# A change to a kernel

A Trainium2 kernel in Tile. Each change is traced through the code before it is run; then its result is given, and at the end why.

## The inputs

From the reference program:

~~~python
D_MODEL = 1024
BATCH = 1
SEQ = 256
DEPTH = 4
N_MIXERS = 3
D_FF = 2816
EPS = 1e-6
GDN_HEADS = 8
GDN_DK = 128
GDN_DV = 128
GDN_CONV = 4
GDN_CHUNK = 64
SC_WIDTH = 3
NSA_HEADS = 16
NSA_KV_HEADS = 4
NSA_GROUP = NSA_HEADS // NSA_KV_HEADS
NSA_DH = 64
CMP_BLOCK = 32
CMP_STRIDE = 16
CMP_HIDDEN = 256
SLC_BLOCK = 64
SLC_TOPK = 16
N_LOCAL = 2
WINDOW = 512
NSA_Q_BLOCK = 32
ROPE_THETA = 10000.0
NEG = -1e30
FORCE = 1e9
N_GDN = (DEPTH + 2) // 3
N_SC = (DEPTH + 1) // 3
N_NSA = DEPTH // 3
kernel_name = "hybrid_gdn_shortconv_nsa_macaron"
~~~

The reference program's inputs, by name, type and shape:

~~~text
x: float32 [1, 256, 1024]
positions: int32 [1, 256]
ffn_norm: float32 [4, 2, 1024]
ffn_w_gate_up: float32 [4, 2, 1024, 5632]
ffn_w_down: float32 [4, 2, 2816, 1024]
mixer_norm: float32 [4, 1024]
gdn_w_in: float32 [2, 1024, 4112]
gdn_conv_w: float32 [2, 4, 3072]
gdn_A_log: float32 [2, 8]
gdn_dt_bias: float32 [2, 8]
gdn_out_norm: float32 [2, 128]
gdn_w_out: float32 [2, 1024, 1024]
sc_w_in: float32 [1, 1024, 3072]
sc_conv_w: float32 [1, 3, 1024]
sc_w_out: float32 [1, 1024, 1024]
nsa_w_in: float32 [1, 1024, 2608]
nsa_q_norm: float32 [1, 64]
nsa_k_norm: float32 [1, 3, 64]
nsa_cmp_pe: float32 [1, 2, 32, 64]
nsa_cmp_w1: float32 [1, 2, 2048, 256]
nsa_cmp_b1: float32 [1, 2, 256]
nsa_cmp_w2: float32 [1, 2, 256, 64]
nsa_cmp_b2: float32 [1, 2, 64]
nsa_w_out: float32 [1, 1024, 1024]
~~~

## The kernel

This version passes the check below. Parts that the changes do not touch are left out, as marked.

~~~python
from contextlib import ExitStack
import concourse.bass as bass
import concourse.tile as tile
from concourse import mybir
from concourse._compat import with_exitstack
F32 = mybir.dt.float32
F32R = mybir.dt.float32r
BF16 = mybir.dt.bfloat16
I32 = mybir.dt.int32
AF = mybir.ActivationFunctionType
OP = mybir.AluOpType
AX = mybir.AxisListType
D = 1024
S = 256
DFF = 2816
KT = D // 128
FT = DFF // 128
EPS = 1e-6
ROPE_THETA = 10000.0
PI, TWO_PI = 3.1415925, 6.283185307179586
TWO_PI_PARTS = (6.28125, 0.0019350051879882812, 3.0199159819e-07)
ROUND = 12582912.0
GELU = 0.7978845608028654
class Weights:
    ROOM, LOADS = 6, 4
    def __init__(self, tc, ctx):
        self.nc = tc.nc
        self.raw_pool = ctx.enter_context(tc.tile_pool(name="raw", bufs=self.LOADS))
        self.part_pool = ctx.enter_context(tc.tile_pool(name="parts", bufs=self.ROOM))
        self.srcs, self.halves, self.last, self.kept = [], [], {}, set()
        self.raw, self.parts = {}, {}
        self.loaded = self.high = self.low = self.retired = self.freed = 0
    def add(self, srcs, halves):
        first, piece = len(self.srcs), len(self.halves) // 2
        self.srcs += srcs
        for n, view in halves:
            self.last[first + n] = len(self.halves)
            self.halves.append((first + n, view))
        return list(range(piece, len(self.halves) // 2))
    def keep(self, srcs):
        first = len(self.srcs)
        self.srcs += srcs
        self.kept.update(range(first, len(self.srcs)))
        return list(range(first, len(self.srcs)))
    def plain(self, c):
        return self.raw[c]
    def release(self, c):
        self.kept.remove(c)
        self.last[c] = -1
        self.free()
    def free(self):
        while self.freed < self.loaded and self.freed not in self.kept and self.last[self.freed] < self.low:
            self.freed += 1
        self.load()
    @staticmethod
    def view(t, dims):
        n = 1
        for d in dims:
            n *= d
        names = "abc"[:len(dims)]
        return t[:, :n].rearrange(f"p ({' '.join(names)}) -> p {' '.join(names)}", **dict(zip(names, dims)))
    def load(self):
        while self.loaded < min(self.freed + self.LOADS, len(self.srcs)):
            src = self.srcs[self.loaded]
            raw = self.view(self.raw_pool.tile([128, 2048], F32, name="raw"), src.shape[1:])
            if len(src.shape) == 4:
                for b in range(src.shape[2]):
                    self.nc.sync.dma_start(raw[:, :, b], src[:, :, b])
            else:
                self.nc.sync.dma_start(raw, src)
            self.raw[self.loaded] = raw
            self.loaded += 1
    def half(self, g):
        c, view = self.halves[g]
        return view(self.raw[c])
    def hi(self):
        g = self.high
        if g >= len(self.halves) or g >= self.retired + self.ROOM or self.halves[g][0] >= self.loaded:
            return
        raw = self.half(g)
        self.parts[g] = [self.view(self.part_pool.tile([128, 1024], F32R, name=x), raw.shape[1:])
                         for x in ("whi", "wlo")]
        self.nc.scalar.activation(self.parts[g][0], raw, AF.Copy)
        self.high += 1
    def lo(self, engine=None):
        g = self.low
        if g >= self.high:
            return
        (engine or self.nc.vector).tensor_sub(self.parts[g][1], self.half(g), self.parts[g][0])
        self.low += 1
        self.free()
    def ahead(self, i):
        while self.high < min(2 * i + 2, len(self.halves), self.retired + self.ROOM):
            before = self.high
            self.hi()
            self.lo()
            if self.high == before:
                break
        while self.low < self.high:
            self.lo()
    def use(self, i):
        assert 2 * i + 2 <= min(len(self.halves), self.retired + self.ROOM)
        self.ahead(i)
        assert self.low >= 2 * i + 2
    def retire(self, i):
        self.retired = 2 * i + 2
    def part(self, i, k):
        n = self.parts[2 * i][0].shape[1]
        return [x[:, k % n] for x in self.parts[2 * i + k // n]]
@with_exitstack
def kernel_body(ctx, tc, plan, a, out):
    nc = tc.nc
    ctx.enter_context(tc.manual_schedule())
    const = ctx.enter_context(tc.tile_pool(name="const", bufs=1))
    big = ctx.enter_context(tc.tile_pool(name="big", bufs=1))
    work = ctx.enter_context(tc.tile_pool(name="work", bufs=2))
    psum = ctx.enter_context(tc.tile_pool(name="psum", bufs=1, space=bass.MemoryType.PSUM))
    W = Weights(tc, ctx)
    def bank(tag="acc"):
        return psum.tile([128, 512], F32, name=tag, tag=tag, bufs=4)
    def mid():
        return bank("mid")
    def b8(dt, name, shape=(KT, S)):
        return big.tile([128, *shape], dt, name=name, tag="b8", bufs=10)
    def t2(name, shape=(2, S), dt=F32):
        return work.tile([128, *shape], dt, name=name, tag="t2", bufs=8)
    def add_pairs(w):
        w = w.rearrange("(k p) (t n) -> p k t n", p=128, t=2)
        ids = []
        for c in range(0, w.shape[3], 256):
            ids += W.add([w[:, h:h + 4, :, c:c + 256] for h in (0, 4)],
                         [(h, lambda r, s=s: r[:, :, :, s * 128:(s + 1) * 128]) for s in range(2) for h in range(2)])
        return ids
    def add_rows(w, rows):
        w = w.rearrange("(k p) n -> p k n", p=128)
        ids = []
        for c in range(0, rows // 128, 2):
            ids += W.add([w[:, c:c + 2]], [(0, lambda r, s=s: r[:, s:s + 1]) for s in range(2)])
        return ids
    def add_cols(w, c0, n):
        w = w.rearrange("(k p) n -> p k n", p=128)
        ids = []
        for c in range(c0, c0 + n, 512):
            ids += W.add([w[:, h:h + 4, c:c + 512] for h in (0, 4)],
                         [(h, lambda r, s=s: r[:, :, s * 256:(s + 1) * 256]) for s in range(2) for h in range(2)])
        return ids
    def add_wide(w, c):
        w = w.rearrange("(k p) n -> p k n", p=128)
        return W.add([w[:, h:h + 4, c:c + 512] for h in (0, 4)],
                     [(h, lambda r, s=s: r[:, 2 * s:2 * s + 2]) for h in range(2) for s in range(2)])
    steps = []
    for kind, layer, i in plan:
        if kind == "ffn":
            steps.append((add_pairs(a["ffn_w_gate_up"][layer, i]), add_rows(a["ffn_w_down"][layer, i], DFF)))
        if kind == "gdn":
            w = a["gdn_w_in"][i]
            steps.append((add_pairs(w[:, :2 * D]), add_pairs(w[:, 2 * D:4 * D]), add_rows(a["gdn_w_out"][i], D)))
        if kind == "nsa":
            w = a["nsa_w_in"][i]
            w1 = a["nsa_cmp_w1"][i].rearrange("s (h m p) n -> s h p m n", h=2, p=128)
            steps.append((add_wide(w, 1536), add_cols(w, 1024, 512), add_wide(w, 2048), W.keep([w1[0, 0], w1[0, 1]]),
                          add_wide(w, 0), W.keep([w1[1, 0], w1[1, 1]]), add_wide(w, 512),
                          add_rows(a["nsa_w_out"][i], D)))
        if kind == "sc":
            w = a["sc_w_in"][i]
            steps.append((add_pairs(w[:, D:]), add_cols(w, 0, D), add_rows(a["sc_w_out"][i], D)))
    W.load()
    ij = const.tile([128, 128], I32, name="ij")
    nc.gpsimd.iota(ij, pattern=[[1, 128]], base=0, channel_multiplier=-1)
    ident = const.tile([128, 128], F32, name="ident")
    nc.vector.tensor_scalar(ident, ij, 0.0, None, op0=OP.is_equal)
    ones = const.tile([128, 128], F32, name="ones")
    nc.vector.memset(ones, 1.0)
    neghalf = const.tile([128, 16], F32, name="neghalf")
    nc.vector.memset(neghalf, -0.5)
    x = const.tile([128, KT, S], F32, name="x")
# ... lines 177 to 181 left out
    p = bank()
    nc.tensor.transpose(p[:, :96], norm_rows, ident[:96, :96])
    norms = const.tile([128, 96], F32, name="norms")
    nc.vector.tensor_copy(norms, p[:, :96])
# ... lines 186 to 194 left out
    def norm_start():
        n = Normed()
        n.hi, n.lo = b8(F32R, "xhi"), b8(F32R, "xlo")
        n.sq = b8(F32, "sq")
        return n
    def norm_hi(n, k, col):
        for kk in (k, k + 1):
            nc.scalar.activation(n.hi[:, kk], x[:, kk], AF.Copy, scale=norms[:, col + kk:col + kk + 1])
        nc.scalar.activation(n.sq[:, k:k + 2], x[:, k:k + 2], AF.Square)
    def norm_lo(n, k, col):
        for kk in (k, k + 1):
            nc.vector.scalar_tensor_tensor(n.lo[:, kk], x[:, kk], norms[:, col + kk:col + kk + 1], n.hi[:, kk],
                                           op0=OP.mult, op1=OP.subtract)
    def norm_squares(n):
        for m in (4, 2, 1):
            nc.vector.tensor_add(n.sq[:, :m], n.sq[:, :m], n.sq[:, m:2 * m])
    def norm_sums(n):
        p = bank()
        for t in range(2):
            nc.tensor.matmul(p[:, t:t + 1], n.sq[:, 0, t * 128:(t + 1) * 128], ones[:, :1], start=True, stop=True)
        n.r = work.tile([128, 2], F32, name="rcol")
        nc.vector.tensor_scalar(n.r, p[:, :2], 1.0 / D, EPS, op0=OP.mult, op1=OP.add)
        nc.gpsimd.tensor_tensor(n.r, n.r, neghalf[:, :2], op=OP.pow)
    def norm_rows(n):
        dg = t2("dg", (2, 128))
        for t in range(2):
            nc.vector.tensor_scalar(dg[:, t], ident, n.r[:, t:t + 1], None, op0=OP.mult)
        p = bank()[:, :S]
        nc.tensor.matmul(p, ones, dg, start=True, stop=True)
        W.lo()
        n.rb = work.tile([128, S], F32, name="rb")
        nc.vector.tensor_copy(n.rb, p)
    def mm3(o, w, x, first, last):
        nc.tensor.matmul(o, w[0], x[0], start=first, stop=False, skip_group_check=True)
        nc.tensor.matmul(o, w[0], x[1], start=False, stop=False, skip_group_check=True)
        nc.tensor.matmul(o, w[1], x[0], start=False, stop=last, skip_group_check=True)
    def pair(tag="acc"):
        return bank(tag).rearrange("p (s t) -> p s t", s=2)
    def rest(steps):
        while True:
            try:
                next(steps)
            except StopIteration as end:
                return end.value
    def add_rows_steps(pieces, inputs, ktiles, scale, next_col):
        outs = [pair("mid") for _ in range(4)]
        nn = None
# ... lines 242 to 268 left out
    def add_rows_out(*args):
        return rest(add_rows_steps(*args))
    def two_cols(j, acc, ks, n):
        for k in ks:
            hi, lo = W.part(j, k)
            if len(hi.shape) == 2:
                hi, lo = (v.rearrange("p (s c) -> p s c", s=2) for v in (hi, lo))
            for s in range(2):
                mm3(acc[:, s], (hi[:, s], lo[:, s]), (n.hi[:, k], n.lo[:, k]), k == 0 and s == 0, k == KT - 1)
    def dense(j, n, between=None):
        acc = pair()
        W.use(j)
        two_cols(j, acc, range(4), n)
        if between:
            between()
        two_cols(j, acc, range(4, KT), n)
        W.retire(j)
        return acc
    def two_first(pieces, n):
        accs = [dense(pieces[0], n), pair()]
        W.use(pieces[1])
# ... lines 290 to 300 left out
        return accs
    def ffn(pieces, n, next_col, loads):
        gu, dn = pieces
        hh, hl = [], []
# ... lines 305 to 323 left out
        accs = two_first(gu, n)
# ... lines 325 to 332 left out
    sc_taps = const.tile([128, 24], F32, name="sc_taps")
    def sc_consts():
        sc_rows = t2("sc_rows", (128,))[:24]
        nc.gpsimd.dma_start(sc_rows, a["sc_conv_w"].rearrange("l w (k p) -> (l w k) p", p=128))
        p = bank()
        nc.tensor.transpose(p[:, :24], sc_rows, ident[:24, :24])
        nc.vector.tensor_copy(sc_taps, p[:, :24])
    def sc(pieces, n, next_col):
        cx, bs, outs = pieces
# ... lines 342 to 359 left out
        accs = two_first(cx, n)
        rb2 = work.tile([128, S], F32, name="rb2", bufs=1)
# ... lines 362 to 379 left out
    G = Gdn()
    dram = ctx.enter_context(tc.tile_pool(name="dram", bufs=1, space=bass.MemoryType.DRAM))
    def small(name, shape, dt=F32):
        return work.tile([128, *shape], dt, name=name, bufs=1)
    def gdn_masks():
# ... lines 385 to 389 left out
        def shifted(src, n, f):
            nc.vector.tensor_scalar(i, src, n, None, op0=OP.logical_shift_right)
            nc.vector.tensor_copy(f, i)
            nc.vector.tensor_scalar(o, i, 1, None, op0=OP.bitwise_and)
        def before(n, name):
            p, c, d = (ff[:, q] for q in range(3))
            m = const.tile([128, 128], F32, name=name)
            shifted(ic, n, c)
            shifted(ip, n, p)
            nc.vector.tensor_copy(m, o)
            nc.vector.tensor_sub(d, p, c)
            nc.vector.scalar_tensor_tensor(m, d, 1.0, m, op0=OP.is_equal, op1=OP.mult)
            return m, p
        G.half = const.tile([128, 8], F32, name="half")
        nc.vector.memset(G.half, 0.5)
        G.m1, p = before(5, "gm1")
        i32 = t2("i32", (8, 32), I32)
        nc.gpsimd.iota(i32, pattern=[[-4, 8], [1, 32]], base=0, channel_multiplier=0)
        G.eye32 = const.tile([128, 8, 32], F32, name="eye32")
        nc.vector.tensor_copy(G.eye32, i32)
        nc.vector.tensor_scalar(G.eye32, G.eye32, p[:, :1], None, op0=OP.is_equal)
        G.m2, _ = before(6, "gm2")
        G.tri = const.tile([128, 128], F32, name="tri")
        nc.vector.tensor_scalar(G.tri, ij, 0.0, None, op0=OP.is_ge)
        if not hasattr(G, "identb"):
            G.identb = const.tile([128, 128], BF16, name="identb")
            nc.vector.tensor_copy(G.identb, ident)
        G.neg = const.tile([128, 2, 128], BF16, name="trineg")
# ... lines 418 to 493 left out
    def converted(k, engine=None):
        if k in (1, 3):
            W.hi()
        if k == 4:
            W.lo(engine)
        if k == 6:
            W.lo()
    def tiles(j, n, engine=None):
        acc = pair()
        W.use(j)
        for k in range(KT):
            if k:
                yield
            two_cols(j, acc, [k], n)
            converted(k, engine)
        W.retire(j)
        return [acc]
    class Dense:
        def __init__(self, work):
            self.tails, self.done = [], 0
            self.steps, self.finished = self.run(work), False
        def run(self, work):
            for products, tail in work:
                acc = yield from products
                self.tails.append(tail(acc))
                yield
            self.finished = True
        def pump(self):
            self.tails = [t for t in self.tails if next(t, self) is not self]
        def fill(self, steps):
            for _ in range(steps):
                next(self.steps, None)
                self.done += 1
                self.pump()
        def until(self, step):
            self.fill(max(0, step - self.done))
        def meet(self, condition):
            while not condition():
                self.fill(1)
            print("met", self.done)
        def products(self):
            for _ in self.steps:
                self.done += 1
                self.pump()
    def l2(name, shape=(2, S), dt=F32):
        return work.tile([128, *shape], dt, name=name, tag="l2", bufs=5)
    def wait(steps):
        for _ in range(steps):
            yield
    def conv_silu(t, taps, tiles, o):
        for s, m in enumerate(tiles):
            nc.scalar.activation(o[:, s], t[:, s], AF.Copy, scale=taps[:, 72 + m:73 + m])
        yield from wait(2)
        for s, m in enumerate(tiles):
            for j in (1, 2, 3):
                c = (3 - j) * 24 + m
                nc.vector.scalar_tensor_tensor(o[:, s, j:], t[:, s, :S - j], taps[:, c:c + 1], o[:, s, j:],
                                               op0=OP.mult, op1=OP.add)
        yield from wait(4)
        nc.scalar.activation(t, o, AF.Tanh, scale=0.5)
        yield from wait(2)
        nc.vector.scalar_tensor_tensor(o, t, 1.0, o, op0=OP.add, op1=OP.mult)
    def four(tag="mid"):
        return bank(tag).rearrange("p (x c) -> p x c", x=4)
    def gdn(pieces, n, next_col, g):
        qk, vg, outs = pieces
        ss = small("ss", (2, 4, 2, 2))
        cq = small("gcq", (2, 4, 2))
        QK, H = {}, []
# ... lines 563 to 569 left out
        def scaled(acc):
            while not hasattr(n, "rb"):
                yield
            t = t2("g_t")
            nc.vector.tensor_mul(t, acc, n.rb[:, None, :].to_broadcast([128, 2, S]))
            yield
            return t
        def head_in(h, acc):
            t = yield from scaled(acc)
            o = l2("g_qk")
            yield from conv_silu(t, g.taps, (h, 8 + h), o)
            yield from wait(3)
            QK[h] = o
        def head_mid(h):
# ... lines 584 to 613 left out
        def vg_in(m, acc):
# ... lines 615 to 619 left out
            yield from conv_silu(t[:, :1], g.taps, (16 + m,), o)
            yield from wait(3)
            p = bank()[:, :256].rearrange("p (t c) -> p t c", t=2)
            for t in range(2):
# ... lines 624 to 628 left out
        def lanes(q):
# ... lines 630 to 646 left out
            db = dram.tile([4, 8, 32, 32], F32, name="db", bufs=2)
            di = dram.tile([4, 8, 32, 32], F32, name="di", bufs=2)
# ... lines 649 to 656 left out
            X = t2("g_inv", (2, 8, 32))
            V, T = X[:, 0], X[:, 1].rearrange("p e c -> p (e c)")
            nc.gpsimd.tensor_copy(V, G.eye32)
            yield from wait(3)
            M = h.ivt
            flat = db.rearrange("b h e c -> (b h) (e c)")
            nc.sync.dma_start(M.rearrange("p x c -> p (x c)"),
                              bass.AP(tensor=flat.tensor, offset=flat.offset, ap=[[0, 4], [1024, 32], [1, 1024]]))
            yield from wait(6)
            M = M.rearrange("p x (y c) -> p (x y) c", c=32)
            for k in range(31):
# ... lines 668 to 674 left out
            for r in range(4):
                nc.sync.dma_start(di.rearrange("b h (i r) c -> (b h) r i c", r=4)[:, r], V[32 * r:32 * r + 32])
            yield from wait(4)
            for b in range(4):
                r = slice(32 * b, 32 * b + 32)
                nc.sync.dma_start(h.iv[r, :, r], di[b].rearrange("h e c -> e h c"))
            yield from wait(16 if q == 0 else 10)
            h.ready = True
        def merges(q, tag):
            h = H[q]
            iv, ivt = ([v[:, 4 * x:4 * x + 4] for x in range(2)] for v in (h.iv, h.ivt))
            B = [h.B[:, 4 * x:4 * x + 4] for x in range(2)]
# ... lines 687 to 712 left out
        def scan(q, tag):
            h = H[q]
            D = h.D.rearrange("p (e t) -> p e t", t=2)
            v = h.v.rearrange("p (e t) c -> p e t c", t=2)
            iv, wT = h.iv, h.ivt[:, :4]
            def every(f):
                p = four(tag)
                for e in range(4):
                    f(e, p[:, e])
                return p
# ... lines 723 to 731 left out
            def new(e, o):
                nc.tensor.matmul(o, iv[:, 2 * e + 1], v[:, e, 1], start=True, stop=False)
                nc.tensor.matmul(o, wT[:, e], h.S[:, e], start=False, stop=True)
# ... lines 735 to 737 left out
            def out(e, o):
                nc.tensor.matmul(o, h.qd[:, e], h.S[:, e], start=True, stop=False)
                nc.tensor.matmul(o, h.ga[:, e, 1, 0], v[:, e, 1], start=False, stop=True)
# ... lines 741 to 770 left out
        dense = Dense([(tiles(qk[h], n, nc.gpsimd if h > 1 else None), lambda acc, h=h: head_in(h, acc[0])) for h in range(8)]
                      + [(tiles(vg[m], n), lambda acc, m=m: vg_in(m, acc[0])) for m in range(8)])
# ... lines 773 to 779 left out
        for _, steps in zip(decays, (2, 11, 2)):
            dense.fill(steps)
        for h in range(8):
# ... lines 783 to 785 left out
            if h % 4 == 3:
                dense.tails.append(lanes(h // 4))
                dense.pump()
        def during(chain, steps):
            for _ in chain:
                dense.fill(steps)
# ... lines 792 to 794 left out
        def outputs(q, tag):
            s, f = scan(q, tag), [finish(q, t, tag) for t in range(2)]
            for stage in ((s,), (s,), (s, f[0]), (s, f[0]), (f[1], f[0]), (f[1],), (f[1],)):
                for x in stage:
                    next(x)
                yield
# ... lines 801 to 803 left out
        early = iter(range(15))
        def filled(steps):
            for _ in range(steps):
                if next(early, None) is not None:
                    next(rows)
# ... lines 809 to 811 left out
        for chain, steps in ((merges(1, "acc"), 1), (outputs(1, "acc"), 1)):
# ... lines 813 to 815 left out
    def rows_of(dst, src):
        nc.gpsimd.dma_start(dst, bass.AP(tensor=src.tensor, offset=src.offset, ap=[[0, 128], [1, dst.shape[1]]]))
    def nsa_loads(g, i):
# ... lines 819 to 843 left out
        if not hasattr(G, "identb"):
            G.identb = const.tile([128, 128], BF16, name="identb")
            nc.vector.tensor_copy(G.identb, ident)
        g.neg = const.tile([128, 128], BF16, name="nneg")
# ... lines 848 to 857 left out
        T = l2("nang", (8, 32 * 2))
# ... lines 859 to 861 left out
        ang, n, v, sn, cs = (T[:, q].rearrange("p (t f) -> p t f", t=2) for q in range(1, 6))
# ... lines 863 to 877 left out
        g.vc = c[:, 768:1792].rearrange("p (g x d) -> p g x d", g=4, x=4)
        for q, w in ((0, 0), (1, 2), (2, 3)):
            for h in range(2):
                own, other = (g.rows[:, w, None, 32 * x:32 * x + 32].to_broadcast([128, 2, 32]) for x in (h, 1 - h))
                f = slice(32 * h, 32 * h + 32)
                nc.vector.tensor_mul(g.rope[:, q, 0, :, f], cs, own)
                nc.vector.scalar_tensor_tensor(g.rope[:, q, 1, :, f], sn, 2.0 * h - 1.0, other,
                                               op0=OP.mult, op1=OP.mult)
        nc.vector.tensor_mul(g.rows[:, 1], g.rows[:, 1], g.rows[:, 0])
        nc.gpsimd.memset(g.vc, 0.0)
    def wide(js, n, engine=None):
        accs = [bank(), bank()]
        for q, j in enumerate(js):
            W.use(j)
            for kk in range(4):
                k = 4 * q + kk
                wh, wl = W.part(j, kk)
                for t in range(2):
                    if k or t:
                        yield
                    xh, xl = (v[:, k, t * 128:(t + 1) * 128] for v in (n.hi, n.lo))
                    nc.tensor.matmul(accs[t], xh, wh, start=k == 0, stop=False)
                    nc.tensor.matmul(accs[t], xh, wl, start=False, stop=False)
                    nc.tensor.matmul(accs[t], xl, wh, start=False, stop=k == KT - 1)
                    converted(2 * kk + t, engine)
            W.retire(j)
        return accs
    def nsa(pieces, n, next_col, g):
        sel, cc, win, w1k, q0, w1v, q1, outs = pieces
        ready = set()
        gates = small("ngates", (2, 16, 3))
        r2 = small("nr2", (2,))
        def gate_products():
            p = bank()[:48, :S]
            for k in range(KT):
                if k:
                    yield
                mm3(p, [v[:, k] for v in g.wg], (n.hi[:, k], n.lo[:, k]), k == 0, k == KT - 1)
            return p
        def gates_in(acc):
            c = t2("gate_rows", (S,))[:48]
            nc.scalar.activation(c, acc, AF.Copy)
            rh = small("nrh", (2,))
            nc.vector.tensor_scalar(rh, n.r, 0.5, None, op0=OP.mult)
            nc.vector.scalar_tensor_tensor(r2, n.r, 1.0 / 64, n.r, op0=OP.mult, op1=OP.mult)
            yield from wait(2)
            p = mid()[:, :96].rearrange("p (t c) -> p t c", t=2)
            for t in range(2):
                nc.tensor.transpose(p[:, t], c[:, t * 128:(t + 1) * 128], ident[:48, :48])
            yield
            for t in range(2):
                nc.scalar.activation(gates[:, t], p[:, t].rearrange("p (h x) -> p h x", x=3), AF.Tanh,
                                     scale=rh[:, t:t + 1])
            yield
            nc.vector.tensor_scalar(gates, gates, 0.5, 0.5, op0=OP.mult, op1=OP.add)
        kv2 = b8(F32, "kv2", (2, 4, S))
        blk = [l2("blk", (8, 4, 15)) for _ in range(2)]
        def cc_in(s, acc):
            while not hasattr(n, "rb"):
                yield
            ev = t2("ev")
            nc.vector.tensor_mul(ev, acc, n.rb[:, None, :].to_broadcast([128, 2, S]))
            yield from wait(2)
            nc.gpsimd.dma_start(kv2[:64, s, 1::2], ev[64:])
            nc.gpsimd.dma_start(kv2[64:, s, 0::2, :S - 1], ev[:64, :, 1:])
            nc.scalar.activation(kv2[:64, s, 0::2], ev[:64], AF.Copy)
            nc.scalar.activation(kv2[64:, s, 1::2, :S - 1], ev[64:, :, 1:], AF.Copy)
            yield from wait(8 if s == 0 else 10)
            while s and "blk" not in ready:
                yield
            for h in range(2):
                src = kv2[:, s, :, 16 * h:16 * h + 240].rearrange("p g (c m l) -> p g c m l", c=15, l=2)[..., 0]
                pe = g.pe[:, None, 16 * s + 8 * h:16 * s + 8 * h + 8].to_broadcast([128, 15, 8])
                for q in range(4):
                    nc.vector.tensor_add(blk[h][:, :, q].rearrange("p m c -> p c m"), src[:, q], pe)
                yield
            ready.add(("blk", s))
        def compress(s, ws):
            ph = mid()[:, :128].rearrange("p (x c) -> p x c", x=2)
            for h in range(2):
                w1 = W.plain(ws[h])
                for x in range(2):
                    if h + x:
                        yield
                    for m in range(8):
                        nc.tensor.matmul(ph[:, x, :60], w1[:, m, x * 128:(x + 1) * 128],
                                         blk[h][:, m].rearrange("p g c -> p (g c)"), start=h + x + m == 0,
                                         stop=h == 1 and m == 7, skip_group_check=True)
                W.release(ws[h])
            ready.add("blk")
            return ph
        hk = small("nhk", (2, 60))
        kc2 = small("nkc2", (4, 2, 16))
        def compressed(s, ph):
            z = t2("cz", (4, 2, 60))
            v, u, w = z[:, 0], z[:, 1], z[:, 2]
            for x in range(2):
                nc.vector.tensor_scalar(v[:, x], ph[:, x, :60], g.pe[:, 32 + 2 * s + x:33 + 2 * s + x], None, op0=OP.add)
            nc.vector.tensor_mul(u, v, v)
            nc.vector.tensor_scalar(u, u, 0.044715, 1.0, op0=OP.mult, op1=OP.add)
            nc.vector.tensor_mul(u, u, v)
            yield
            nc.scalar.activation(w, u, AF.Tanh, scale=GELU)
            yield from wait(2)
            if s == 0:
                nc.vector.scalar_tensor_tensor(hk, w, 1.0, v, op0=OP.add, op1=OP.mult)
                yield from wait(2)
                p = mid()
                for x in range(2):
                    nc.tensor.matmul(p[:60, :64], hk[:, x], g.w2[:, 0, x], start=x == 0, stop=x == 1)
                yield
                kc = t2("kc", (2, 64))[:60]
                nc.vector.scalar_tensor_tensor(kc[:, 0], p[:60, :64], 0.5, g.rows[:60, 4], op0=OP.mult, op1=OP.add)
                yield
                ms = small("ncms", (1,))[:60]
                nc.scalar.activation(kc[:, 1], kc[:, 0], AF.Square, accum_out=ms)
                yield
                nc.vector.tensor_scalar(ms, ms, 1.0 / 64, EPS, op0=OP.mult, op1=OP.add)
                nc.gpsimd.tensor_tensor(ms, ms, neghalf[:60, :1], op=OP.pow)
                yield from wait(2)
                nc.vector.scalar_tensor_tensor(kc[:, 1], kc[:, 0], ms, g.rows[:60, 1], op0=OP.mult, op1=OP.mult)
                nc.vector.tensor_copy(kc[:, 0], kc[:, 1])
                nc.vector.memset(kc2, 0.0)
                yield from wait(2)
                p = mid()
                nc.tensor.transpose(p[:, :60], kc, ident[:60, :60])
                yield
                for x in range(2):
                    r = slice(64 * x, 64 * x + 64)
                    nc.vector.tensor_copy(kc2[r, :, x, :15], p[r, :60].rearrange("p (g c) -> p g c", c=15))
            else:
                nc.vector.scalar_tensor_tensor(w, w, 1.0, v, op0=OP.add, op1=OP.mult)
                hv = []
                for x in range(2):
                    hv.append(t2("hv", (4, 4, 32)))
                    nc.gpsimd.memset(hv[x], 0.0)
                    h = w[:, x].rearrange("p (g c) -> p g c", c=15)[:, :, None]
                    nc.vector.tensor_copy(hv[x][..., :15], h.to_broadcast([128, 4, 4, 15]))
                yield from wait(2)
                p = mid()[:, :256].rearrange("p (g d) -> p g d", g=4)
                for h in range(4):
                    for x in range(2):
                        nc.tensor.matmul(p[:, h], hv[x][:, h].rearrange("p a c -> p (a c)"), g.w2[:, 1, x],
                                         start=x == 0, stop=x == 1)
                yield
                for x in range(4):
                    r = slice(32 * x, 32 * x + 32)
                    nc.vector.scalar_tensor_tensor(g.vc[r, :, x], p[r], 0.5,
                                                   g.rows[r, 5, None, :].to_broadcast([32, 4, 64]),
                                                   op0=OP.mult, op1=OP.add)
            ready.add(("compressed", s))
# ... lines 1029 to 1031 left out
        def root(r, t, scale):
            nc.vector.tensor_scalar(r, r, r2[:, t:t + 1], EPS, op0=OP.mult, op1=OP.add)
            flat = r if len(r.shape) == 2 else r.rearrange("p a b -> p (a b)")
            nc.gpsimd.tensor_tensor(flat, flat, neghalf[:, :flat.shape[1]], op=OP.pow)
            yield from wait(3)
            nc.vector.tensor_scalar(r, r, n.r[:, t:t + 1], scale, op0=OP.mult, op1=OP.mult)
        def rotate(src, cos, sin, shape):
            c, b = t2("rot_c", shape[1:]), t2("rot_s", shape[1:])
            nc.vector.tensor_mul(c, src, cos.to_broadcast(shape))
            half = [*shape[:-1], 32]
            for h in range(2):
                f, o = slice(32 * h, 32 * h + 32), slice(32 - 32 * h, 64 - 32 * h)
                nc.vector.tensor_mul(b[..., f], src[..., o], sin[..., f].to_broadcast(half))
            return c, b
        def twice(x):
            return x[:, :, None, :].to_broadcast([128, 4, 2, 64])
        def branch_in(br, accs):
            for t in range(2):
                nc.scalar.activation(kv[:, t, br, :256], accs[t][:, :256], AF.Copy)
                nc.scalar.activation(kv[:, t, br, 256:], accs[t][:, 256:], AF.Copy, scale=n.r[:, t:t + 1])
                sq = t2("ksq", (4, 64))
                nc.scalar.activation(sq, accs[t][:, :256].rearrange("p (g d) -> p g d", d=64), AF.Square)
                yield from wait(2)
                nc.vector.tensor_reduce(kr[:, t, br], sq, axis=AX.X, op=OP.add)
                yield
            while br == 0:
                if ("kr", 1) in ready:
                    return
                yield
            for t in range(2):
                yield from root(kr[:, t], t, 1.0)
                x = kv[:, t, :, :256].rearrange("p b (g d) -> p b g d", d=64)
                y, b = rotate(x, g.rope[:, 1:, 0, t, None, :], g.rope[:, 1:, 1, t, None, :], [128, 2, 4, 64])
                nc.vector.tensor_add(y, y, b)
                for b in range(2):
                    d = t2("kdup", (4, 2, 64))
                    nc.vector.tensor_mul(d, twice(y[:, b]),
                                         kr[:, t, b, :, None, None].to_broadcast([128, 4, 2, 64]))
                    yield from wait(2)
                    p = four()
                    for h in range(4):
                        nc.tensor.transpose(p[:, h], d[:, h], ident)
                    yield
                    c = slice(t * 128, (t + 1) * 128)
                    nc.scalar.activation(kT[0][:, b, :, c], p, AF.Copy)
                    yield
                    nc.vector.tensor_sub(kT[1][:, b, :, c], p, kT[0][:, b, :, c])
            ready.add(("kr", 1))
        Q = {}
        def queries_in(b, accs):
            f = Q[b] = Gdn()
            f.qr = b8(F32R, "qr", (8, S))
            qs = b8(F32, "qs", (2048,))
            f.qs = qs[:, :1024].rearrange("p (g t) -> p g t", t=S)
            f.pc = qs[:, 1024:1536].rearrange("p (t g c) -> p t g c", t=2, g=2)
            for t in range(2):
                c = slice(t * 128, (t + 1) * 128)
                x = accs[t].rearrange("p (h d) -> p h d", d=64)
                sq = t2("qsq", (8, 64))
                nc.scalar.activation(sq, x, AF.Square)
                yield
                r = work.tile([128, 8], F32, name="nqr")
                nc.vector.tensor_reduce(r, sq, axis=AX.X, op=OP.add)
                yield from root(r, t, 0.125)
                q = t2("qs", (8, 64))
                nc.vector.tensor_mul(q, x, r[:, :, None].to_broadcast([128, 8, 64]))
                y, sn = rotate(q, g.rope[:, 0, 0, t, None, :], g.rope[:, 0, 1, t, None, :], [128, 8, 64])
                yield from wait(2)
                p = four()
                for h in range(4):
                    nc.tensor.transpose(p[:, h], q[:, 2 * h:2 * h + 2], ident)
                yield
                nc.scalar.activation(f.qs[:, :, c], p, AF.Copy)
                for m in (0, 4):
                    d = t2("qdup", (4, 2, 64))
                    nc.vector.tensor_add(d, twice(y[:, m:m + 4]), twice(sn[:, m:m + 4]))
                    yield from wait(2)
                    p = four()
                    for h in range(4):
                        nc.tensor.transpose(p[:, h], d[:, h], ident)
                    yield
                    nc.scalar.activation(f.qr[:, m:m + 4, c], p, AF.Copy)
                    yield
                    nc.vector.tensor_sub(f.qr[64:, m:m + 4, c], p[64:], f.qr[64:, m:m + 4, c])
            ready.add(("queries", b))
            while ("compressed", 1) not in ready or ("compressed", 0) not in ready:
                yield
            for t in range(2):
                yield from compressed_weights(b, t)
            ready.add(("pc", b))
        def compressed_weights(b, t):
            f = Q[b]
            p = mid()[:, :128].rearrange("p (h c) -> p h c", c=16)
# ... lines 1125 to 1128 left out
            yield
            nc.vector.tensor_add(s, p, g.cneg[:, t, None, :].to_broadcast([128, 8, 16]))
            m = work.tile([128, 8], F32, name="ncm")
            nc.vector.tensor_reduce(m, s, axis=AX.X, op=OP.max)
            nc.vector.tensor_sub(s, s, m[:, :, None].to_broadcast([128, 8, 16]))
            pc = t2("pc", (8, 32))
            nc.gpsimd.memset(pc, 0.0)
            yield
            nc.scalar.activation(s, s, AF.Exp)
# ... lines 1138 to 1140 left out
            nc.vector.scalar_tensor_tensor(m, gates[:, t, 8 * b:8 * b + 8, 0], g.any[:, t:t + 1], m,
                                           op0=OP.mult, op1=OP.mult)
            nc.vector.tensor_mul(pc[:, :, :16], s, m[:, :, None].to_broadcast([128, 8, 16]))
            yield from wait(2)
            p = mid()[:, :256].rearrange("p (g c) -> p g c", g=2)
            for h in range(2):
                nc.tensor.transpose(p[:, h], pc[:, 4 * h:4 * h + 4], ident)
            yield
            nc.scalar.activation(f.pc[:, t], p, AF.Copy)
        def cc_item(s):
            return tiles(cc[s], n), lambda acc: cc_in(s, acc[0])
        dense = Dense([(wide(sel, n, nc.gpsimd), lambda accs: branch_in(0, accs)), cc_item(0),
                       (gate_products(), gates_in), cc_item(1),
                       (wide(win, n, nc.gpsimd), lambda accs: branch_in(1, accs)),
                       (compress(0, w1k), lambda ph: compressed(0, ph)),
                       (wide(q0, n, nc.gpsimd), lambda accs: queries_in(0, accs)),
                       (compress(1, w1v), lambda ph: compressed(1, ph)),
                       (wide(q1, n, nc.gpsimd), lambda accs: queries_in(1, accs))])
        dense.fill(10)
        norm_sums(n)
        dense.fill(2)
        norm_rows(n)
        dense.meet(lambda: ("queries", 0) in ready and ("kr", 1) in ready)
        z = []
        items = [(h, t, x) for h in range(4) for t in range(2) for x in range(4)]
        P, PT, PO = {}, {}, {}
        tag = "mid"
        def scores(h, t, x):
            nk = 128 * (t + 1)
            p = pair(tag)
            q = Q[h // 2].qr[:, 4 * (h % 2) + x, t * 128:(t + 1) * 128]
            nc.tensor.matmul(p[:, :, :nk], q, kT[0][:, :, h, :nk], start=True, stop=False, skip_group_check=True)
            nc.tensor.matmul(p[:, :, :nk], q, kT[1][:, :, h, :nk], start=False, stop=False, skip_group_check=True)
            nc.tensor.matmul(p[:, :, nk - 128:nk], G.identb, g.neg[:, None, :].to_broadcast([128, 2, 128]),
                             start=False, stop=True, skip_group_check=True)
            nm, sm = work.tile([128, 2], F32, name="nnm", bufs=4), work.tile([128, 2], F32, name="nsm", bufs=4)
            nc.vector.tensor_reduce(nm, p[:, :, :nk], axis=AX.X, op=OP.max, negate=True)
            e = P[h, t, x] = t2("np")
            for b in range(2):
                nc.scalar.activation(e[:, b, :nk], p[:, b, :nk], AF.Exp, bias=nm[:, b:b + 1],
                                     accum_out=sm[:, b:b + 1])
            yield
            nc.vector.reciprocal(sm, sm)
            nc.vector.tensor_mul(sm, sm, gates[:, t, 4 * h + x, 1:])
            for b in range(2):
                nc.vector.tensor_scalar(e[:, b, :nk], e[:, b, :nk], sm[:, b:b + 1], None, op0=OP.mult)
        def turned(h, t, x):
            e = P.pop((h, t, x))
            pt = bank(tag).rearrange("p (b k c) -> p b k c", b=2, k=2)
            for b in range(2):
                for k in range(t + 1):
                    nc.tensor.transpose(pt[:, b, k], e[:, b, k * 128:(k + 1) * 128], ident)
            o = PT[h, t, x] = t2("npt", (2, 2, 128))
            if x % 2:
                nc.vector.tensor_copy(o[:, :, :t + 1], pt[:, :, :t + 1])
            else:
                nc.scalar.activation(o[:, :, :t + 1], pt[:, :, :t + 1], AF.Copy)
        def values(h, t, x):
            if (t, x) == (0, 0):
                PO[h] = pair()
            c = slice(t * 128, (t + 1) * 128)
            if x % 2 == 0:
                nc.tensor.matmul(PO[h][:, x // 2, c], g.vc[:, h, x:x + 2], Q[h // 2].pc[:, t, h % 2],
                                 start=t + x == 0, stop=False, skip_group_check=True)
            o = PO[h][64 * (x % 2):64 * (x % 2) + 64, x // 2, c]
            pt = PT.pop((h, t, x))
            for b in range(2):
                for k in range(t + 1):
                    nc.tensor.matmul(o, kv[:, k, b, 256 + 64 * h:320 + 64 * h], pt[:, b, k], start=False,
                                     stop=b == 1 and k == t, skip_group_check=True)
            if (t, x) == (1, 3):
                if not z:
                    z.extend((b8(F32R, "nzh"), b8(F32R, "nzl")))
                hs = slice(2 * h, 2 * h + 2)
                nc.scalar.activation(z[0][:, hs], PO[h], AF.Copy)
                nc.vector.tensor_sub(z[1][:, hs], PO[h], z[0][:, hs])
        rows = add_rows_steps(outs, lambda k: (z[0][:, k], z[1][:, k]), KT, 1.0, next_col)
        taken = 0
        running = []
        for q in range(len(items) + 3):
            if q == 16:
                dense.meet(lambda: ("queries", 1) in ready)
            if q == 19:
                dense.meet(lambda: not dense.tails)
                tag = "acc"
            if q == 3:
                dense.meet(lambda: ("pc", 0) in ready)
            if q < len(items):
                running.append(scores(*items[q]))
                next(running[-1])
            if 1 <= q <= len(items):
                next(running.pop(0), None)
            if 2 <= q < len(items) + 2:
                turned(*items[q - 2])
            if 3 <= q:
                values(*items[q - 3])
            if dense.tails or not dense.finished:
                dense.fill(2)
            elif tag == "acc" and taken < 8 * ((q - 4) // 8):
                next(rows)
                taken += 1
        return rest(rows)
    cols = []
    for kind, layer, i in plan:
        cols.append((layer * 2 + i) * 8 if kind == "ffn" else 64 + layer * 8)
    cols.append(None)
    n = norm_start()
    for k in range(0, KT, 2):
# ... lines 1249 to 1252 left out
    def loads_of(kind, i):
        return gdn_loads(g, i) if kind == "gdn" else nsa_loads(g, i) if kind == "nsa" else iter(())
    g = Gdn()
    rest(loads_of(plan[0][0], plan[0][2]))
    for q, (kind, layer, i) in enumerate(plan):
        if kind == "ffn":
            then = (plan[q + 1:q + 2] or plan[:1])[0]
            n = ffn(steps[q], n, cols[q + 1], loads_of(then[0], then[2]))
        if kind == "gdn":
            n = gdn(steps[q], n, cols[q + 1], g)
# ... lines 1263 to 1274 left out
PLAN = [("ffn", 0, 0), ("gdn", 0, 0), ("ffn", 0, 1),
# ... lines 1276 to 1278 left out
_INS = ["x", "positions", "ffn_norm", "ffn_w_gate_up", "ffn_w_down", "mixer_norm",
# ... lines 1280 to 1283 left out
_OUTS = [((1, 256, 1024), "float32")]
def build(inputs, plan=PLAN):
# ... lines 1286 to 1291 left out
    for name in _INS:
        a = _np.ascontiguousarray(inputs[name])
        arrays[f"in_{name}_dram"] = a
        args[name] = nc.dram_tensor(f"in_{name}_dram", a.shape, _mybir.dt.from_np(a.dtype),
                                    kind="ExternalInput").ap()
    outs = [nc.dram_tensor(f"out_{i}_dram", shape, _mybir.dt.from_np(_np.dtype(dtype)),
# ... lines 1298 to 1301 left out
def kernel(**inputs):
    from concourse.bass_utils import run_bass_kernel_spmd as _run
    nc, arrays = build(inputs)
    r = _run(nc, [arrays], core_ids=[0])
    return r.results[0]["out_0_dram"]
~~~

## The check

Each version is built for the chip and then run in the instruction-level simulator with its race detector on. The run must end, and the outputs must be finite and agree with the reference within bounds. A version can fail by a data race, a semaphore race, a deadlock, NaN or inf, wrong values, a read of memory that it has not written, or a refusal by the build. The simulator fills memory that was never written with NaN and refuses most reads of bytes that still belong to an earlier tile. Tile gives a tile its slot at its first write; tiles of one tag take their slots in the order in which the code first writes them, while other ready work may be reordered; a deadlock over slots is found when the kernel is built.

## Change 1, to the kernel above

~~~diff
--- before.py
+++ after.py
@@ -158,8 +158,8 @@
         if kind == "nsa":
             w = a["nsa_w_in"][i]
             w1 = a["nsa_cmp_w1"][i].rearrange("s (h m p) n -> s h p m n", h=2, p=128)
-            steps.append((add_wide(w, 1536), add_cols(w, 1024, 512), add_wide(w, 2048), W.keep([w1[0, 0], w1[0, 1]]),
-                          add_wide(w, 0), W.keep([w1[1, 0], w1[1, 1]]), add_wide(w, 512),
+            steps.append((add_wide(w, 1536), add_wide(w, 2048), add_wide(w, 0), add_cols(w, 1024, 512),
+                          W.keep([w1[0, 0], w1[0, 1]]), add_wide(w, 512), W.keep([w1[1, 0], w1[1, 1]]),
                           add_rows(a["nsa_w_out"][i], D)))
         if kind == "sc":
             w = a["sc_w_in"][i]
@@ -903,7 +903,7 @@
             W.retire(j)
         return accs
     def nsa(pieces, n, next_col, g):
-        sel, cc, win, w1k, q0, w1v, q1, outs = pieces
+        sel, win, q0, cc, w1k, q1, w1v, outs = pieces
         ready = set()
         gates = small("ngates", (2, 16, 3))
         r2 = small("nr2", (2,))
@@ -919,7 +919,6 @@
             nc.scalar.activation(c, acc, AF.Copy)
             rh = small("nrh", (2,))
             nc.vector.tensor_scalar(rh, n.r, 0.5, None, op0=OP.mult)
-            nc.vector.scalar_tensor_tensor(r2, n.r, 1.0 / 64, n.r, op0=OP.mult, op1=OP.mult)
             yield from wait(2)
             p = mid()[:, :96].rearrange("p (t c) -> p t c", t=2)
             for t in range(2):
@@ -1102,17 +1101,19 @@
                     nc.tensor.transpose(p[:, h], q[:, 2 * h:2 * h + 2], ident)
                 yield
                 nc.scalar.activation(f.qs[:, :, c], p, AF.Copy)
-                for m in (0, 4):
-                    d = t2("qdup", (4, 2, 64))
-                    nc.vector.tensor_add(d, twice(y[:, m:m + 4]), twice(sn[:, m:m + 4]))
-                    yield from wait(2)
+                nc.vector.tensor_add(y, y, sn)
+                d = [t2("qd", (4, 2, 64), F32R) for _ in range(2)]
+                for m in range(2):
+                    ym = y[:, 4 * m:4 * m + 4]
+                    nc.scalar.activation(d[m][:, :, 0], ym, AF.Copy)
+                    nc.vector.tensor_sub(d[m][:, :, 1], ym, d[m][:, :, 0])
+                yield from wait(3)
+                for m in range(2):
                     p = four()
                     for h in range(4):
-                        nc.tensor.transpose(p[:, h], d[:, h], ident)
+                        nc.tensor.transpose(p[:, h], d[m][:, h].bitcast(F32), ident)
                     yield
-                    nc.scalar.activation(f.qr[:, m:m + 4, c], p, AF.Copy)
-                    yield
-                    nc.vector.tensor_sub(f.qr[64:, m:m + 4, c], p[64:], f.qr[64:, m:m + 4, c])
+                    nc.scalar.activation(f.qr[:, 4 * m:4 * m + 4, c], p, AF.Copy)
             ready.add(("queries", b))
             while ("compressed", 1) not in ready or ("compressed", 0) not in ready:
                 yield
@@ -1149,21 +1150,24 @@
             nc.scalar.activation(f.pc[:, t], p, AF.Copy)
         def cc_item(s):
             return tiles(cc[s], n), lambda acc: cc_in(s, acc[0])
-        dense = Dense([(wide(sel, n, nc.gpsimd), lambda accs: branch_in(0, accs)), cc_item(0),
-                       (gate_products(), gates_in), cc_item(1),
+        dense = Dense([(wide(sel, n, nc.gpsimd), lambda accs: branch_in(0, accs)),
                        (wide(win, n, nc.gpsimd), lambda accs: branch_in(1, accs)),
+                       (wide(q0, n, nc.gpsimd), lambda accs: queries_in(0, accs)),
+                       (gate_products(), gates_in), cc_item(0), cc_item(1),
                        (compress(0, w1k), lambda ph: compressed(0, ph)),
-                       (wide(q0, n, nc.gpsimd), lambda accs: queries_in(0, accs)),
-                       (compress(1, w1v), lambda ph: compressed(1, ph)),
-                       (wide(q1, n, nc.gpsimd), lambda accs: queries_in(1, accs))])
+                       (wide(q1, n, nc.gpsimd), lambda accs: queries_in(1, accs)),
+                       (compress(1, w1v), lambda ph: compressed(1, ph))])
         dense.fill(10)
         norm_sums(n)
         dense.fill(2)
         norm_rows(n)
+        nc.vector.scalar_tensor_tensor(r2, n.r, 1.0 / 64, n.r, op0=OP.mult, op1=OP.mult)
         dense.meet(lambda: ("queries", 0) in ready and ("kr", 1) in ready)
         z = []
         items = [(h, t, x) for h in range(4) for t in range(2) for x in range(4)]
         P, PT, PO = {}, {}, {}
+        zero = small("zero", (1,), BF16)
+        nc.vector.memset(zero, 0.0)
         tag = "mid"
         def scores(h, t, x):
             nk = 128 * (t + 1)
@@ -1198,17 +1202,20 @@
         def values(h, t, x):
             if (t, x) == (0, 0):
                 PO[h] = pair()
+                nc.tensor.matmul(PO[h], G.identb, zero[:, :1, None].to_broadcast([128, 2, S]), start=True, stop=False,
+                                 skip_group_check=True)
             c = slice(t * 128, (t + 1) * 128)
-            if x % 2 == 0:
-                nc.tensor.matmul(PO[h][:, x // 2, c], g.vc[:, h, x:x + 2], Q[h // 2].pc[:, t, h % 2],
-                                 start=t + x == 0, stop=False, skip_group_check=True)
             o = PO[h][64 * (x % 2):64 * (x % 2) + 64, x // 2, c]
             pt = PT.pop((h, t, x))
             for b in range(2):
                 for k in range(t + 1):
                     nc.tensor.matmul(o, kv[:, k, b, 256 + 64 * h:320 + 64 * h], pt[:, b, k], start=False,
-                                     stop=b == 1 and k == t, skip_group_check=True)
+                                     stop=False, skip_group_check=True)
             if (t, x) == (1, 3):
+                for q in range(2):
+                    for y in range(2):
+                        nc.tensor.matmul(PO[h][:, y, q * 128:(q + 1) * 128], g.vc[:, h, 2 * y:2 * y + 2],
+                                         Q[h // 2].pc[:, q, h % 2], start=False, stop=True, skip_group_check=True)
                 if not z:
                     z.extend((b8(F32R, "nzh"), b8(F32R, "nzl")))
                 hs = slice(2 * h, 2 * h + 2)
@@ -1223,7 +1230,7 @@
             if q == 19:
                 dense.meet(lambda: not dense.tails)
                 tag = "acc"
-            if q == 3:
+            if q == 10:
                 dense.meet(lambda: ("pc", 0) in ready)
             if q < len(items):
                 running.append(scores(*items[q]))
@@ -1235,7 +1242,7 @@
             if 3 <= q:
                 values(*items[q - 3])
             if dense.tails or not dense.finished:
-                dense.fill(2)
+                dense.fill(3)
             elif tag == "acc" and taken < 8 * ((q - 4) // 8):
                 next(rows)
                 taken += 1
~~~

### Trace

1. The diff, hunk by hunk.
- `steps.append` for nsa: source order becomes sel, win, q0, cc, w1k (kept), q1, w1v (kept), outs. It touches the `raw` and `parts` slots.
- The unpacking in `nsa` is reordered to match.
- `gates_in`: the write of `r2` is removed.
- `queries_in`: `y += sn`, two F32R `t2` tiles `qd` holding rounded and remainder parts, a 3-step wait, transposes of the bitcast tiles, and one ACT copy into `f.qr`.
- The `Dense` list is now sel, win, q0, gates, cc0, cc1, compress 0, q1, compress 1.
- `r2` is written after `norm_rows(n)`.
- New bf16 tile `zero`, with a memset.
- `values`: a zero matmul opens the bank, and the compressed-value matmuls move to `(t, x) == (1, 3)`.
- The meet on `("pc", 0)` moves from q 3 to q 10, and `fill(2)` becomes `fill(3)`.

2. Weight order. Does the load order agree with the use order? Sources are added as sel 2, win 2, q0 2, cc 2, w1k 2, q1 2, w1v 2. The Dense list consumes them in that order. With `LOADS = 4` and `freed` stopped at w1k[0], `loaded` reaches w1k[0]+4, which covers w1k and both q1 sources. After both w1k releases, `freed` passes w1k and `load()` brings in w1v. `W.plain(ws[h])` therefore finds its key both times. This closes.

3. `r2`. Who reads it first? `root` does, inside the tails of branch_in and queries_in. `wide(sel)` has 4·2·2 = 16 bodies, so its tail starts at step 16. The code has filled 10 + 2 = 12 steps when `r2` is written, and `n.r` was made in `norm_sums`. The write precedes every read.

4. Step arithmetic of `Dense`. `fill` runs `next(self.steps, None)` and then `self.pump()`. An item with b bodies yields b-1 times, and then `self.tails.append(tail(acc))` and `yield` finish step b. The new tail runs for the first time in that same step's pump. Step numbers in the new order are:
- sel 1-16, win 17-32, q0 33-48
- gates 49-56 (8 values of k)
- cc0 57-64, cc1 65-72 (`tiles` has 8 values of k)
- compress 0 73-76 (h, x = 4 bodies)
- q1 77-92, compress 1 93-96

5. Who writes `blk` before `compress(0)` reads it? The only writer is `cc_in`: `nc.vector.tensor_add(blk[h][:, :, q]...`. Its run for s = 0 goes as follows.
- Pump 64: `n.rb` exists since step 12, so the `while not hasattr(n, "rb")` loop yields nothing. `ev` is written. `wait(2)` yields in pumps 64 and 65.
- Pump 66: the DMAs and ACT copies into `kv2`. `wait(8 if s == 0 else 10)` yields in pumps 66, 67, ..., 73, eight in all.
- Pump 74: `"blk" not in ready` is only tested for s = 1, so the adds into `blk[0]` are emitted, followed by one yield.
- Pump 75: the adds into `blk[1]`.

The reader is `compress(0, w1k)`. Its first body, at h = 0, x = 0, has no yield before it and emits eight matmuls reading `blk[h][:, m]` in step 73. Step 74, before pump 74, emits h = 0, x = 1. Step 75, before pump 75, emits h = 1, x = 0 on `blk[1]`.

So the matmuls of step 73 are written in the code before any write of `blk[0]`, and those of step 75 before any write of `blk[1]`. Nothing in `compress` checks `ready` first.

6. Is the count off by one through the pump order? If the tail's first run were one pump later, the writes would move to pump 75, which is worse. Could steps be added between cc0 and compress? Only cc1 stands between them, with exactly 8 bodies, and `converted` and `W.use` yield nothing. `meet` and `fill` both advance steps and pumps together, so no caller adds a bare pump here. In the old order cc0's tail began at step 24, and compress 0 began at step 57 after gates, cc1 and win; the adds came in pumps 34 and 35. The gap of 33 steps has shrunk to 9, while the first write needs 10.

7. What does the early read meet? Dependencies are tracked from the code's order, so a read emitted before the write gets no wait on it; the later add would instead be ordered after the read. `blk[0]` is an `l2` tile that gets its slot at its first write, which has not occurred. The read is of a tile never written. Its bytes are either unfilled or belong to an earlier `l2` tile.

8. `queries_in`. Is the high/low split still right? `d[m][:, :, 0]` is the rounded copy and `[:, :, 1]` is the fp32 value minus it, so after the transpose partitions 0-63 hold the high part and 64-127 the low part. The ACT copy to F32R keeps the high part and the low part. The removed subtract produced the same pair. `p` is fp32, matching the bitcast input and `ident`. No fault here.

9. `acc` banks. q0's second accumulator is last read near pump 64. Gates and cc0 add two more tiles, within four slots, and gates is read at once. The readers do not need a later PE write into that slot, so no cycle appears.

10. `values`. The Trainium skill's page on PSUM says that a `first_mm` matmul clears the bits of the whole bank on the quadrants written and overwrites its output. The zero matmul covers 128 partitions by 2·256 = 512 fp32 columns, exactly one bank, and sets every bit. Everything later adds onto zero. The operands are bf16 with bf16 and both are in SBUF. `zero` is memset before use. The inner `q` is local to `values`.

11. The `pc` meet. `values(0, 1, 3)` is item 7, called at q = 10, after the meet at the top of that iteration. For h = 2 the read comes at q = 26, after the meet on empty tails at 19. The moved reads are covered. The body of `compressed_weights` is partly left out and is not needed for the verdict.

12. Weighing. Weight order, `r2`, the query split, the zeroed bank and the meet all close. The reads of `blk` in steps 73 and 75 before the adds of pumps 74 and 75 follow from fixed generator counts, so they hold on every schedule. The forecast is a read of a tile not yet written, met at the first matmul of `compress(0, w1k)`.

Verdict before the run: it reads memory that it has not written, or goes out of bounds (chance of passing: 5 in 100).

### Result

The version read memory that it had not written, or went out of bounds.

~~~text
RuntimeError: Attempt to read data for sbuf tensor blk_14622 (id: 1495) accessed memory that's potentially conflicting with
  - g_qk_3280 (line 539, id: 363)
  - nang_13219 (line 539, id: 1364)
~~~

## Trying a fix

Step 5 found it: blk_14622 is read in step 73 before pump 74 adds to it, on bytes tied to g_qk_3280 and nang_13219. The eight gate bodies, which take no weight piece, must follow cc0; placed after cc1, they would finish gates too late for scores.

~~~diff
--- before.py
+++ after.py
@@ -1154,5 +1154,5 @@
                        (wide(win, n, nc.gpsimd), lambda accs: branch_in(1, accs)),
                        (wide(q0, n, nc.gpsimd), lambda accs: queries_in(0, accs)),
-                       (gate_products(), gates_in), cc_item(0), cc_item(1),
+                       cc_item(0), (gate_products(), gates_in), cc_item(1),
                        (compress(0, w1k), lambda ph: compressed(0, ph)),
                        (wide(q1, n, nc.gpsimd), lambda accs: queries_in(1, accs)),
~~~

cc0 now ends at step 56, so blk is written in pumps 66 and 67, before step 73. The cc1 adds come in pumps 84 and 85, before step 93. gates is finished in pump 68, before the first scores at 72. ev and gate_rows trade two-pump lifetimes, and the schedule after 72 is unchanged. The earlier first write of kv2 and the unexecuted value path remain risks. Chance of passing: 84 in 100.

The patched version passed the check.

The run confirms that the patched version passes the check; it was not run on a chip. The patch cures the fault by putting the adds into `blk` ahead of the reads in the code. It gives up the place of the gate products before cc0. The "must follow cc0" is too strong, since it holds only of a repair that moves this item. The "schedule after 72 is unchanged" holds of the item steps from 73 on and of the cc1 tail, but not of the cc0 tail, whose adds leave pumps 74 and 75 for 66 and 67. The handoff in `compress` still rests on counts.

## Why change 1 failed

The rule comes from the check's text and the trace: a tile gets its slot at its first write, and a read is ordered only after writes that stand before it in the code. `compress` tests nothing, so before change 1 distance alone protected it: the adds fell in pumps 34 and 35, and its first read in step 57. A chip would be harmed: by code order the first products use bytes other than the intended `blk` sums (not run).

The trace in hindsight. Step 5 decided it, with step 4's numbering; step 7 named the kind of failure. The item ranges of step 4 and the gaps of 33 and 9 in step 6 hold. The result settles step 7's open alternative: the bytes lay under earlier `l2` tiles. Step 12's "first matmul of `compress(0, w1k)`" stays likely, since the message names no instruction. The pass of the patched version shows no second fault behind the first. Step 11 set aside the partly omitted `compressed_weights`, and the verdict did not rest on that body.

To carry over. When a change reorders interleaved generators whose handoff rests on fixed `wait` counts, recount for each read the step that emits it against the pump of the last write that it needs, and look for a `ready` test between them.
